# A change to a kernel

A Trainium2 kernel in Tile for eight cores. Each change is traced through the code before it is run; then its result is given, and at the end why.

## The inputs

From the reference program:

~~~python
D_MODEL = 1024
BATCH = 1
SEQ = 512
DEPTH = 1
MEM_LEN = 256
MOBA_HEADS = 8
MOBA_HEAD_DIM = 64
MOBA_BLOCK = 256
MOBA_TOPK = 3
FOX_HEADS = 8
FOX_HEAD_DIM = 64
MEM_HEADS = 4
MEM_HEAD_DIM = 128
Q_BLOCK = 128
ROPE_THETA = 500000.0
ROPE_FRACTION_DIV = 4
N_BRANCHES = 3
D_FF = ((-((-8 * D_MODEL) // 3)) + 255) // 256 * 256
NORM_EPS = 1e-6
MOBA_WIDTH = MOBA_HEADS * MOBA_HEAD_DIM
FOX_WIDTH = FOX_HEADS * FOX_HEAD_DIM
MEM_WIDTH = MEM_HEADS * MEM_HEAD_DIM
IN_SIZES = (MOBA_WIDTH,) * 3 + (FOX_WIDTH,) * 3 + (FOX_HEADS, MEM_WIDTH) + (D_MODEL,) * N_BRANCHES
D_IN = sum(IN_SIZES)
kernel_name = "hybrid_moba_fox_memory_layer"
_drawn_inputs = setup_float32
def setup_float32(seed: int = 0) -> dict:
    key = jax.random.key(0)
    ks = jax.random.split(key, 24)
    L = DEPTH
    def normal(k, shape, scale):
        return jax.random.normal(k, shape, jnp.float32) * scale
    def gain(k, shape):
        return 1.0 + 0.1 * jax.random.normal(k, shape, jnp.float32)
    return {
        "x": normal(ks[0], (BATCH, SEQ, D_MODEL), 1.0),
        "mem": normal(ks[1], (BATCH, MEM_LEN, D_MODEL), 1.0),
        "g_mix": gain(ks[2], (L, D_MODEL)),
        "w_in": normal(ks[3], (L, D_MODEL, D_IN), D_MODEL ** -0.5),
        "b_forget": 4.0 + 0.5 * jax.random.normal(ks[4], (L, FOX_HEADS), jnp.float32),
        "g_q_moba": gain(ks[5], (L, MOBA_HEAD_DIM)),
        "g_k_moba": gain(ks[6], (L, MOBA_HEAD_DIM)),
        "g_q_fox": gain(ks[7], (L, FOX_HEAD_DIM)),
        "g_k_fox": gain(ks[8], (L, FOX_HEAD_DIM)),
        "g_q_mem": gain(ks[9], (L, MEM_HEAD_DIM)),
        "g_k_mem": gain(ks[10], (L, MEM_HEAD_DIM)),
        "g_mem": gain(ks[11], (L, D_MODEL)),
        "w_mem_kv": normal(ks[12], (L, D_MODEL, 2 * MEM_WIDTH), D_MODEL ** -0.5),
        "w_br_moba": normal(ks[13], (L, MOBA_WIDTH, D_MODEL), MOBA_WIDTH ** -0.5),
        "w_br_fox": normal(ks[14], (L, FOX_WIDTH, D_MODEL), FOX_WIDTH ** -0.5),
        "w_br_mem": normal(ks[15], (L, MEM_WIDTH, D_MODEL), MEM_WIDTH ** -0.5),
        "w_out": normal(ks[16], (L, D_MODEL, D_MODEL), D_MODEL ** -0.5),
        "g_ffn": gain(ks[17], (L, D_MODEL)),
        "w_gate": normal(ks[18], (L, D_MODEL, D_FF), D_MODEL ** -0.5),
        "w_up": normal(ks[19], (L, D_MODEL, D_FF), D_MODEL ** -0.5),
        "w_down": normal(ks[20], (L, D_FF, D_MODEL), D_FF ** -0.5),
    }
def setup_float32(seed=0):
    import zlib
    import numpy as np
    out = dict(_drawn_inputs(seed))
    spreads = {}
    factors = {'g_q_moba': 5.983,
     'g_k_moba': 5.891,
     'g_q_fox': 4.584,
     'g_k_fox': 4.977,
     'g_q_mem': 8.0,
     'g_k_mem': 8.0,
     'g_mem': 6.234}
    for name, (base, spread) in spreads.items():
        noise = np.random.default_rng([zlib.crc32(name.encode()), seed]).standard_normal(out[name].shape)
        drawn = base * np.exp(spread * noise) if base else spread * noise
        out[name] = jnp.asarray(drawn.astype(out[name].dtype))
    for name, factor in factors.items():
        out[name] = (out[name] * factor).astype(out[name].dtype)
    return out
def setup_inputs():
    return {k: jnp.asarray(v).astype(jnp.bfloat16) for k, v in setup_float32(0).items()}
~~~

## The kernel

This version passes the check below. Parts that the changes do not touch are left out, as marked.

~~~python
from contextlib import ExitStack
import ml_dtypes
import numpy as np
from concourse import mybir, bass
bf = mybir.dt.bfloat16
f32 = mybir.dt.float32
AF = mybir.ActivationFunctionType
OP = mybir.AluOpType
AX = mybir.AxisListType
G = [list(range(8))]
ALL = ("core_a", "core_b", "hbm")
EPS = 1e-6
def input_shard_spec():
    return {
        "w_br_moba": (None, None, ALL),
        "w_br_fox": (None, None, ALL),
        "w_br_mem": (None, None, ALL),
        "w_out": (None, None, ALL),
        "w_gate": (None, None, ALL),
        "w_up": (None, None, ALL),
        "w_down": (None, ALL, None),
    }
def kernel(tc, ins, outs):
    _body(tc, ins, outs)
def _body(tc, ins, outs):
    nc = tc.nc
    V, S, P, T = nc.vector, nc.scalar, nc.gpsimd, nc.tensor
    x, mem, w = ins["x"], ins["mem"], ins["w_in"]
    out = outs[0]
    S.preload_act_table_set("natural_log_exp_and_others")
    def after(a, *bs):
        for b in bs:
            tc.add_manual_dep(a.ins, b.ins.name, mybir.DependencyInfo(mybir.DependencyClass.NoSync, mybir.DependencyReason.DATA),
                              reason="engine order")
    ii = np.arange(128)
    cb = np.zeros((128, 5, 128), np.float32)
    cb[:, 0] = np.eye(128)
    cb[:, 1] = (ii[:, None] <= ii[None, :]) * -1.0
    cb[:, 2] = -1.0
    cb[:, 3] = (ii[None, :] > ii[:, None]) * -1e30
    cb[:, 4] = 2 * np.eye(128)
    inv = 1.0 / (500000.0 ** (np.arange(8) * 2.0 / 16))
    ang = (np.arange(512)[:, None] * inv[None, :])
    cf = np.zeros((128, 2, 4, 16), np.float32)
    for t in range(4):
        a = ang[t * 128:(t + 1) * 128]
        cf[:, 0, t] = np.concatenate([np.cos(a), np.cos(a)], 1)
        cf[:, 1, t] = np.concatenate([np.sin(a), -np.sin(a)], 1)
    cbd = nc.inline_tensor(cb.reshape(128, 640).astype(ml_dtypes.bfloat16))
    cfd = nc.inline_tensor(cf.reshape(128, 128))
    es = ExitStack()
    sb = es.enter_context(tc.sbuf_pool(name="sb", bufs=1))
    wk = es.enter_context(tc.sbuf_pool(name="wk", bufs=2))
    w1 = es.enter_context(tc.sbuf_pool(name="w1", bufs=1))
    banks = [es.enter_context(tc.psum_pool(name=f"bank{i}", bufs=1)) for i in range(8)]
    def bank(i, shape, dt=f32):
        return banks[i].tile(shape, dt, name=f"b{i}", tag="b")
    yall = [sb.tile([128, 8, 256], bf, name=f"yall{c}") for c in range(2)]
    ycall = sb.tile([128, 8, 256], bf, name="ycall")
    mall = [sb.tile([128, 8, 128], bf, name=f"ma{c}") for c in range(4)]
    x2all = [sb.tile([128, 8, 128], bf, name=f"xa{c}") for c in range(4)]
    drs = [sb.tile([128, 8, 128], bf, name=f"dr{rt}") for rt in range(4)]
    fas = [sb.tile([128, 8, 128], bf, name=f"fa{rt}") for rt in range(4)]
    kvall = sb.tile([128, 8, 384], bf, name="kvall")
    every = [kvall, *yall, *yall, drs[3], fas[3], ycall, *mall, *x2all, *drs, *fas]
    cc = es.enter_context(tc.collective(replica_groups=G, shared_outs=[e[:] for e in every], sems=len(every)))
    left = list(cc.sems)
    def bcast(dst, src, pat, kind="repeat"):
        r = left.pop(0)
        inc = cc.remote_dma_broadcast_einops(dst, src, remote_sem=r, **{kind: pat})
        cc.wait_inc(r, inc, acquire=[dst])
    idt = sb.tile([128, 128], bf, name="idt")
    S.dma_start(out=idt[:], in_=cbd[:, 0:128])
    cbt = sb.tile([128, 4, 128], bf, name="cbt")
    idb, tri, triones, msk, id2 = idt[:], cbt[:, 0, :], cbt[:, 0:2, :], cbt[:, 2, :], cbt[:, 3, :]
    m1 = cbt[:, 1, :]
    xs = [sb.tile([128, 1024], bf, name=f"xs{t}") for t in range(4)]
    ms = sb.tile([128, 1024], bf, name="ms")
    wq = [sb.tile([128, 8, 194 - 2 * b], bf, name=f"wq{b}") for b in range(2)]
    V.memset(wq[0][:, :, 193:194], 0.0)
    wmk = sb.tile([128, 8, 128], bf, name="wmk")
    wmv = sb.tile([128, 8, 128], bf, name="wmv")
    wc = sb.tile([128, 8, 128], bf, name="wc")
    def cols(src, o, n):
        return src[0, :, bass.ds(o, n)].rearrange("(k p) c -> p k c", p=128)
    def load_x(t):
        nc.sync.dma_start(out=xs[t][:], in_=x[0, 128 * t:128 * t + 128, :])
    load_x(0)
    load_x(1)
    load_x(2)
    pid = nc.sync.partition_id()
    pidv = nc.vector.partition_id()
    h2 = pid // 2
    for b in range(2):
        if b == 1:
            nc.sync.dma_start(out=wq[0][:, :, 192:193], in_=cols(w, pid + 3072, 1))
        for j in range(3):
            nc.sync.dma_start(out=wq[1 - b][:, :, j * 64:j * 64 + 64],
                              in_=cols(w, pid * 64 + (b * 3 + j) * 512, 64))
    bfo = sb.tile([128, 1], bf, name="bfo")
    nc.sync.dma_start(out=bfo[:], in_=ins["b_forget"][0:1, bass.ds(pid, 1)].to_broadcast([128, 1]))
    cft = sb.tile([128, 2, 4, 16], f32, name="cft")
    nc.sync.dma_start(out=cft[:].rearrange("p a b c -> p (a b c)"), in_=cfd[:, :])
    grope = sb.tile([128, 2, 16], bf, name="grope")
    nc.sync.dma_start(out=grope[:, 0, :], in_=ins["g_q_moba"][0:1, 0:16].to_broadcast([128, 16]))
    nc.sync.dma_start(out=grope[:, 1, :], in_=ins["g_k_moba"][0:1, 0:16].to_broadcast([128, 16]))
    nc.sync.dma_start(out=wmk[:], in_=cols(ins["w_mem_kv"], h2 * 128, 128))
    load_x(3)
    nc.sync.dma_start(out=ms[:], in_=mem[0, bass.ds((pid % 2) * 128, 128), :])
    nc.sync.dma_start(out=wc[:], in_=cols(w, h2 * 128 + 3080, 128))
    nc.sync.dma_start(out=cbt[:].rearrange("p a b -> p (a b)"), in_=cbd[:, 128:640])
    gmemb = sb.tile([128, 2, 128], bf, name="gmemb")
    nc.sync.dma_start(out=gmemb[:, 0, :], in_=ins["g_q_mem"][0:1, :].to_broadcast([128, 128]))
    nc.sync.dma_start(out=gmemb[:, 1, :], in_=ins["g_k_mem"][0:1, :].to_broadcast([128, 128]))
    nc.sync.dma_start(out=wmv[:], in_=cols(ins["w_mem_kv"], h2 * 128 + 512, 128))
    grA = sb.tile([16, 128], bf, name="grA")
    S.dma_start(out=grA[0:8, :], in_=ins["g_mix"][0].rearrange("(k p) -> k p", p=128))
    S.dma_start(out=grA[8:16, :], in_=ins["g_mem"][0].rearrange("(k p) -> k p", p=128))
    grB = sb.tile([10, 128], bf, name="grB")
    P.dma_start(out=grB[0:1, 64:128], in_=ins["g_q_moba"][0:1, :])
    P.dma_start(out=grB[0:1, 0:64], in_=ins["g_q_fox"][0:1, :])
    P.dma_start(out=grB[1:2, 64:128], in_=ins["g_k_moba"][0:1, :])
    P.dma_start(out=grB[1:2, 0:64], in_=ins["g_k_fox"][0:1, :])
    P.dma_start(out=grB[2:10, :], in_=ins["g_ffn"][0].rearrange("(k p) -> k p", p=128))
    wg = sb.tile([128, 8, 384], bf, name="wg")
    for b in range(3):
        nc.sync.dma_start(out=wg[:, :, b * 128:b * 128 + 128],
                          in_=w[0, :, bass.ds(pid * 128 + 3592 + 1024 * b, 128)].rearrange("(k p) c -> p k c", p=128))
    wbr = sb.tile([128, 8, 128], bf, name="wbr")
    wbc = sb.tile([128, 4, 128], bf, name="wbc")
    xoT = sb.tile([128, 4, 128], bf, name="xoT")
    wo = sb.tile([128, 8, 128], bf, name="wo")
    wgu = sb.tile([128, 2, 8, 352], bf, name="wgu")
    wdn = sb.tile([128, 3, 1024], bf, name="wdn")
    def load_late():
        nc.sync.dma_start(out=wgu[:, 0], in_=ins["w_gate"][0].rearrange("(k p) c -> p k c", p=128))
        nc.sync.dma_start(out=wbr[64:128], in_=ins["w_br_moba"][0].rearrange("(r d) c -> d r c", d=64))
        nc.sync.dma_start(out=wbr[0:64], in_=ins["w_br_fox"][0].rearrange("(r d) c -> d r c", d=64))
        nc.sync.dma_start(out=wbc[:], in_=ins["w_br_mem"][0].rearrange("(r d) c -> d r c", d=128))
        nc.sync.dma_start(out=wo[:], in_=ins["w_out"][0].rearrange("(r d) c -> d r c", d=128))
    def load_up():
        nc.sync.dma_start(out=wgu[:, 1], in_=ins["w_up"][0].rearrange("(k p) c -> p k c", p=128))
    def load_wdn():
        nc.sync.dma_start(out=wdn[:, 0:2, :], in_=ins["w_down"][0, 0:256, :].rearrange("(k p) c -> p k c", p=128))
        nc.sync.dma_start(out=wdn[0:96, 2, :], in_=ins["w_down"][0, 256:352, :])
    with tc.manual_schedule():
        wz = sb.tile([128, 512], bf, name="wz")
        V.memset(wz[:], 0.0)
        ones = sb.tile([128, 1], bf, name="ones")
        V.memset(ones[:], 1.0)
        sel = sb.tile([33, 128], bf, name="sel")
        V.memset(sel[:], 0.0)
        V.memset(sel[0:1, :], 1.0)
        V.memset(sel[32:33, :], 1.0)
        cka = sb.tile([33, 512], bf, name="cka")
        V.memset(cka[:], 0.0)
        halfp = sb.tile([128, 1], f32, name="halfp")
        V.memset(halfp[:], -0.5)
        epst = sb.tile([128, 1], f32, name="epst")
        V.memset(epst[:], EPS)
        one1 = sb.tile([128, 1], f32, name="one1")
        V.memset(one1[:], 1.0)
        def warm(n):
            d = bank(7, [128, 512])
            for _ in range(n):
                T.matmul(d[:], lhsT=wz[:, 0:128], rhs=wz[:], start=True, stop=True)
        own = sb.tile([128, 1], bf, name="own")
        V.tensor_copy(own[:], wz[:, bass.ds(pidv % 2, 1)])
        warm(6)
        gT = sb.tile([128, 26], f32, name="gT")
        gqk = sb.tile([128, 128], f32, name="gqk")
        ropeC = sb.tile([128, 4, 2, 16], f32, name="ropeC")
        ropeS = sb.tile([128, 4, 2, 16], f32, name="ropeS")
        gqc = sb.tile([128, 1], f32, name="gqc")
        gkc = sb.tile([128, 1], f32, name="gkc")
        stat = sb.tile([128, 8, 3], f32, name="stat")
        xT = sb.tile([128, 4, 8, 128], bf, name="xT")
        mT = sb.tile([128, 1, 8, 128], bf, name="mT")
        def stats(i, src):
            sq = w1.tile([128, 1024], bf, name="sqj")
            S.activation(sq[:], src, AF.Square, accum_out=stat[:, i, 0:1])
        def rstat_eps(i, n):
            V.tensor_scalar(stat[:, i:i + n, 2], stat[:, i:i + n, 0], EPS / 1024, EPS * EPS, OP.mult, OP.add)
        def rstat(i, n, eps=True):
            if eps:
                rstat_eps(i, n)
            S.activation(stat[:, i:i + n, 1], stat[:, i:i + n, 0], AF.Ln, bias=epst[:], scale=1.0 / 1024)
            S.activation(stat[:, i:i + n, 1], stat[:, i:i + n, 1], AF.Exp, scale=-0.5)
        tps = {}
        fillers = []
        def gap():
            if fillers:
                fillers.pop(0)()
        def transp(key, src, b):
            tps[key] = tp = bank(b, [128, 8, 128], bf)
            for k in range(8):
                T.transpose(tp[:, k, :], src[:, k * 128:k * 128 + 128], idb)
        qT = [sb.tile([128, 2, 128], bf, name=f"qT{t}") for t in range(2)]
        kT = sb.tile([128, 4, 128], bf, name="kT")
        vv = [sb.tile([128, 2, 64], bf, name=f"vv{t}") for t in range(4)]
        lfh = sb.tile([128, 4], bf, name="lfh")
        lfl = sb.tile([128, 4], bf, name="lfl")
        ymf = [sb.tile([128, 256], bf, name=f"ymf{c}") for c in range(2)]
        def heads(pj):
            return pj[:, 0:512].rearrange("p (b c) -> p b c", b=2)
        class Pair:
            def __init__(self, p):
                self.p = p
                self.pj = [None, None]
            def proj(self, i, b):
                if self.pj[i] is None:
                    self.pj[i] = bank(2 * self.p + i, [128, 512])
                n = 193 - b
                for k in range(8):
                    T.matmul(self.pj[i][:, 256 * b:256 * b + n], lhsT=xT[:, 2 * self.p + i, k, :], rhs=wq[b][:, k, 0:n],
                             start=(k == 0), stop=(k == 7))
            def norm_sq(self, i):
                if i == 0:
                    self.sq = w1.tile([128, 2, 4, 64], f32, name="sqq")
                S.activation(self.sq[:, i].rearrange("p (b s) d -> p b (s d)", b=2), heads(self.pj[i])[:, :, 0:128], AF.Square)
            def norm_ss(self):
                p, pj = self.p, self.pj
                ps = slice(2 * p, 2 * p + 2)
                ss = wk.tile([128, 2, 4], f32, name="ss")
                V.tensor_reduce(ss[:].rearrange("p t a -> p (t a)"), self.sq[:].rearrange("p t a d -> p (t a) d"), axis=AX.X, op=OP.add)
                gap()
                V.scalar_tensor_tensor(ss[:], ss[:], 1.0 / 64, stat[:, ps, 2].unsqueeze(2).to_broadcast([128, 2, 4]), OP.mult, OP.add)
                self.sc = wk.tile([128, 2, 4], f32, name="sc")
                S.activation(self.sc[:], ss[:], AF.Ln)
                S.activation(self.sc[:], self.sc[:], AF.Exp, scale=-0.5)
            def forget(self, mid=None):
                p, pj = self.p, self.pj
                ps = slice(2 * p, 2 * p + 2)
                self.z = wk.tile([128, 2], f32, name="z")
                self.fa = wk.tile([128, 2], f32, name="fa")
                for i in range(2):
                    V.scalar_tensor_tensor(self.z[:, i:i + 1], pj[i][:, 192:193], stat[:, 2 * p + i, 1:2], bfo[:], OP.mult, OP.add)
                if mid is not None:
                    mid()
                gap()
                V.scalar_tensor_tensor(self.fa[:], self.z[:], -1.0, self.z[:], OP.mult, OP.min)
                S.activation(self.fa[:], self.fa[:], AF.Exp)
                S.activation(self.fa[:], self.fa[:], AF.Ln, bias=one1[:])
            def scale(self):
                p, pj, sc = self.p, self.pj, self.sc
                self.qk = qk = wk.tile([128, 2, 2, 2, 64], bf, name="qk")
# ... lines 247 to 250 left out
                ra = w1.tile([128, 2, 2, 2, 16], f32, name="ra")
# ... lines 252 to 258 left out
            def lf(self):
                p, fa, z = self.p, self.fa, self.z
                V.scalar_tensor_tensor(fa[:], z[:], 0.0, fa[:], OP.min, OP.subtract)
                gap()
                V.tensor_copy(lfh[:, 2 * p:2 * p + 2], fa[:])
                gap()
                V.tensor_tensor(lfl[:, 2 * p:2 * p + 2], fa[:], lfh[:, 2 * p:2 * p + 2], OP.subtract)
            def vals(self):
                for i in range(2):
                    S.activation(vv[2 * self.p + i][:], heads(self.pj[i])[:, :, 128:192], AF.Copy, scale=stat[:, 2 * self.p + i, 1:2])
            def turn(self, bk, bq):
                p, qk = self.p, self.qk
                tk, tq = bank(bk, [128, 2, 128], bf), bank(bq, [128, 2, 128], bf)
                for s, d in ((1, tk), (0, tq)):
                    for i in range(2):
                        T.transpose(d[:, i, :], qk[:, i, s].rearrange("p b d -> p (b d)"), idb)
                V.tensor_scalar(kT[:, 2 * p:2 * p + 2, :], tk[:], gkc[:], None, OP.mult)
                S.activation(qT[p][:], tq[:], AF.Copy, scale=gqc[:])
            def cums(self, b):
                p = self.p
                self.ck = ck = bank(b, [33, 2, 128])
                for i, (rhs, dst) in enumerate(((triones, ck[:]), (tri, ck[:, 1, :]))):
                    for l in (lfh, lfl):
                        T.matmul(dst, lhsT=l[:, 2 * p + i:2 * p + i + 1].to_broadcast([128, 33]), rhs=rhs,
                                 start=(i == 0 and l is lfh), stop=(i == 1 and l is lfl))
            def cums_hi(self):
                p, ck = self.p, self.ck
                c0 = slice(256 * p, 256 * p + 256)
                self.ckf = ckf = ck[:].rearrange("p a b -> p (a b)")
                self.tb = tb = wk.tile([33, 256], bf, name="tb")
                if p == 0:
                    S.copy(tb[32:33], ckf[32:33])
                    S.copy(cka[0:1, c0], ckf[0:1])
                else:
                    S.activation(tb[32:33], ckf[32:33], AF.Identity, bias=cbase[32:33])
                    S.activation(cka[0:1, c0], ckf[0:1], AF.Identity, bias=cbase[0:1])
            def cums_lo(self):
                c0 = slice(256 * self.p, 256 * self.p + 256)
                if self.p == 0:
                    V.tensor_tensor(cka[32:33, c0], self.ckf[32:33], self.tb[32:33], OP.subtract)
                    V.tensor_copy(cbase[:], self.ckf[:, 255:256])
                else:
                    V.scalar_tensor_tensor(cka[32:33, c0], self.ckf[32:33], cbase[32:33], self.tb[32:33], OP.add, OP.subtract)
        cbase = sb.tile([33, 1], f32, name="cbase")
        class Attn:
            def __init__(self, t, *bs, pr=None):
                self.t, self.n, self.bs = t, 128 * (t + 1), bs
                self.nm = w1.tile([128, 2], f32, name=f"nm{t}")
                self.rs = w1.tile([128, 2], f32, name=f"rs{t}")
                self.pr = sb.tile([128, 2, 128 * (t + 1)], bf, name=f"pr{t}") if pr is None else pr
                self.s = [None, None]
            def scores(self, part=False):
                t, n = self.t, self.n
                self.s = [bank(b, [128, n])[:] for b in self.bs]
                for h in (1, 0):
                    T.matmul(self.s[h], lhsT=qT[t // 2][h * 64:h * 64 + 64, t % 2, :],
                             rhs=kT[h * 64:h * 64 + 64, 0:t + 1, :].rearrange("p a b -> p (a b)"), start=True, stop=False)
                for h in (1, 0):
                    T.matmul(self.s[h][:, n - 128:n], lhsT=idb, rhs=msk, start=False, stop=(h == 1))
                if not part:
                    self.scores_b()
            def scores_b(self):
                T.matmul(self.s[0], lhsT=sel[:], rhs=cka[:, 0:self.n], start=False, stop=True)
            def top(self, hs=(1, 0)):
                for h in hs:
                    V.tensor_reduce(self.nm[:, h:h + 1], self.s[h], axis=AX.X, op=OP.max, negate=True)
            def exp(self, hs=(1, 0)):
                for h in hs:
                    S.activation(self.pr[:, h, :], self.s[h], AF.Exp, bias=self.nm[:, h:h + 1], accum_out=self.rs[:, h:h + 1])
            def inv(self):
                self.ri = sb.tile([128, 2], f32, name=f"ri{self.t}")
                V.reciprocal(self.ri[:], self.rs[:])
            def diag(self, E):
                self.dg = sb.tile([128, 2, 128], bf, name=f"dg{self.t}")
                for h in (1, 0):
                    if E is S:
                        S.activation(self.dg[:, h, :], idb, AF.Copy, scale=self.ri[:, h:h + 1])
                    else:
                        V.tensor_scalar(self.dg[:, h, :], idb, self.ri[:, h:h + 1], None, OP.mult)
            def turn(self, *bs):
                t = self.t
                self.pt = [None, None]
                if len(bs) == 1:
                    self.one = bank(bs[0], [128, 2, t + 1, 128])
                    self.pt = [self.one[:, 0], self.one[:, 1]]
                else:
                    self.one = None
                    self.pt = [bank(b, [128, t + 1, 128])[:] for b in bs]
                for h in (1, 0):
                    for j in range(t + 1):
                        T.matmul(self.pt[h][:, j, :], lhsT=self.pr[:, h, j * 128:j * 128 + 128], rhs=self.dg[:, h, :], start=True, stop=True)
            def evac(self, act=True):
                p = sb.tile([128, 2, self.t + 1, 128], bf, name=f"ptb{self.t}")
                self.pts = [p[:, 0], p[:, 1]]
                if self.one is not None:
                    (S.copy if act else V.tensor_copy)(p[:], self.one[:])
                else:
                    q = sb.tile([128, self.t + 1, 128], bf, name=f"pta{self.t}")
                    self.pts[1] = q[:]
                    (S.copy if act else V.tensor_copy)(q[:], self.pt[1])
                    S.copy(p[:, 0], self.pt[0])
            def pv(self, b):
                t = self.t
                self.y = y = bank(b, [128, 128])
                for h in (1, 0):
                    for j in range(t + 1):
                        T.matmul(y[h * 64:h * 64 + 64, :], lhsT=vv[j][:, h, :], rhs=self.pts[h][:, j], start=(j == 0), stop=(j == t))
            def done(self):
                t = self.t
                ts = slice((t % 2) * 128, (t % 2) * 128 + 128)
                V.tensor_copy(ymf[t // 2][:, ts], self.y[:])
                bcast(yall[t // 2][:, :, ts], ymf[t // 2][:, ts], "R p f -> S p R f")
        wkl = sb.tile([128, 8, 128], bf, name="wkl")
        wcl = sb.tile([128, 8, 128], bf, name="wcl")
        wkh = sb.tile([128, 8, 128], bf, name="wkh")
        wch = sb.tile([128, 8, 128], bf, name="wch")
        xhT = sb.tile([128, 2, 8, 128], bf, name="xhT")
        ftmp = [sb.tile([128, 8, 128], f32, name=f"ftmp{i}") for i in range(2)]
        def fold1(src, go, tmp):
            P.tensor_tensor(tmp[:], src[:], gT[:, go:go + 8].unsqueeze(2).to_broadcast([128, 8, 128]), OP.mult)
        def fold2(tmp, hi, lo):
            for ks in (slice(0, 4), slice(4, 8)):
                P.tensor_tensor(lo[:, ks], tmp[:, ks], hi[:, ks], OP.subtract)
        hv = pidv % 2
        kv = sb.tile([128, 384], bf, name="kv")
        kown = sb.tile([128, 2, 384], bf, name="kown")
        yc = sb.tile([128, 256], bf, name="yc")
        class Mem:
            def __init__(self):
                self.pj = {}
                self.kl = sb.tile([128, 2, 128], bf, name="kl")
                self.hi, self.lo = [sb.tile([128, 2, 128], bf, name=f"hl{n}") for n in "ab"]
            def proj(self, g, b, i, lo, ks=range(8)):
                if (g, i) not in self.pj:
                    if g == 0:
                        self.kvb = bank(b, [128, 2, 128])
                    self.pj[g, i] = bank(b, [128, 128])[:] if g else self.kvb[:, 0]
                src, hl = ((mT, (wkh, wkl)), (xhT, (wch, wcl)))[g]
                for k in ks:
                    T.matmul(self.pj[g, i], lhsT=src[:, i, k, :], rhs=hl[lo][:, k, :], start=(k == 0 and not lo), stop=(k == 7 and lo == 1))
            def projv(self, b):
                self.pvv = self.kvb[:, 1]
                for k in range(8):
                    T.matmul(self.pvv, lhsT=mT[:, 0, k, :], rhs=wmv[:, k, :], start=(k == 0), stop=(k == 7))
            def vals(self):
                S.activation(kv[:, 256:384], self.pvv, AF.Copy, scale=self.ksc[:, 1:2])
            def knorm_sq(self):
                self.ksq = w1.tile([128, 128], f32, name="ksq")
                self.kss = w1.tile([128, 2], f32, name="kss")
                S.activation(self.ksq[:], self.pj[0, 0], AF.Square, accum_out=self.kss[:, 0:1])
            def knorm_eps(self):
                rstat_eps(4, 1)
                V.tensor_scalar(self.kss[:, 1:2], stat[:, 4, 0:1], 1.0 / 1024, EPS, OP.mult, OP.add)
            def knorm(self):
                V.scalar_tensor_tensor(self.kss[:, 0:1], self.kss[:, 0:1], 1.0 / 128, stat[:, 4, 2:3], OP.mult, OP.add)
                self.ksc = w1.tile([128, 2], f32, name="ksc")
                S.activation(self.ksc[:], self.kss[:], AF.Ln)
                S.activation(self.ksc[:], self.ksc[:], AF.Exp, scale=-0.5)
            def kfin(self):
                kf = self.ksq
                V.scalar_tensor_tensor(self.kl[:, 0], self.pj[0, 0], self.ksc[:, 0:1], gqk[:], OP.mult, OP.mult)
                V.scalar_tensor_tensor(kf[:], self.pj[0, 0], self.ksc[:, 0:1], gqk[:], OP.mult, OP.mult)
                gap()
                V.tensor_tensor(self.kl[:, 1], kf[:], self.kl[:, 0], OP.subtract)
            def kturn(self, b):
                self.ktt = bank(b, [128, 2, 128], bf)
                for j in range(2):
                    T.transpose(self.ktt[:, j], self.kl[:, j], idb)
            def kevac(self):
                V.tensor_copy(kv[:, 0:256].rearrange("p (a b) -> p a b", a=2), self.ktt[:])
                bcast(kvall[:], kv[:], "R p f -> S p R f")
            def kget(self):
                V.tensor_copy(kown[:], kvall[:, bass.ds((pidv // 2) * 2, 2), :])
            def norm_sq(self):
                self.ss = w1.tile([128, 2], f32, name="ssm")
                for i in range(2):
                    sq = w1.tile([128, 128], f32, name="sqm")
                    S.activation(sq[:], self.pj[1, i], AF.Square, accum_out=self.ss[:, i:i + 1])
            def norm_ss(self):
                ss = self.ss
                V.scalar_tensor_tensor(ss[:], ss[:], 1.0 / 128, stat[:, 5:7, 2], OP.mult, OP.add)
                self.sc = w1.tile([128, 2], f32, name="scm")
                S.activation(self.sc[:], ss[:], AF.Ln)
                S.activation(self.sc[:], self.sc[:], AF.Exp, scale=-0.5)
            def high(self):
                for i in range(2):
                    S.copy(self.hi[:, i], self.pj[1, i])
            def low(self):
                for i in range(2):
                    V.tensor_tensor(self.lo[:, i], self.pj[1, i], self.hi[:, i], OP.subtract)
            def turn(self, b):
                self.tt = bank(b, [128, 2, 2, 128], bf)
                for j, s_ in enumerate((self.hi, self.lo)):
                    for i in range(2):
                        T.transpose(self.tt[:, j, i, :], s_[:, i, :], idb)
            def evac(self):
                t2 = sb.tile([128, 2, 2, 128], bf, name="hlt")
                V.tensor_copy(t2[:], self.tt[:])
                self.qh, self.ql = t2[:, 0], t2[:, 1]
            def scores(self, b, t):
                if t == 0:
                    self.s = [None, None]
                    self.mx, self.nm, self.rs = [w1.tile([128, 2], f32, name=f"{n}m") for n in ("mx", "nm", "rs")]
                    self.pr = w1.tile([128, 2, 256], bf, name="prm")
                self.s[t] = s = bank(b, [128, 256])
                for n, (q, k) in enumerate(((self.qh, 0), (self.qh, 1), (self.ql, 0))):
                    T.matmul(s[:], lhsT=q[:, t, :], rhs=kown[:, :, k * 128:k * 128 + 128], start=(n == 0), stop=(n == 2))
            def top(self, t):
                V.tensor_reduce(self.mx[:, t:t + 1], self.s[t][:], axis=AX.X, op=OP.max)
            def neg(self, t):
                V.scalar_tensor_tensor(self.nm[:, t:t + 1], self.mx[:, t:t + 1], -1.0, self.sc[:, t:t + 1], OP.mult, OP.mult)
            def exp(self, t):
                S.activation(self.pr[:, t], self.s[t][:], AF.Exp, bias=self.nm[:, t:t + 1], scale=self.sc[:, t:t + 1],
                             accum_out=self.rs[:, t:t + 1])
            def diag(self):
                ri = wk.tile([128, 2], f32, name="ri")
                V.reciprocal(ri[:], self.rs[:])
                gap()
                self.dg = w1.tile([128, 2, 128], bf, name="dgm")
                for t in range(2):
                    V.tensor_scalar(self.dg[:, t, :], idb, ri[:, t:t + 1], None, OP.mult)
            def pturn(self, b):
                self.pt = pt = bank(b, [128, 2, 256])
                for t in range(2):
                    for j in range(2):
                        T.matmul(pt[:, j, t * 128:t * 128 + 128], lhsT=self.pr[:, t, j * 128:j * 128 + 128], rhs=self.dg[:, t, :],
                                 start=True, stop=True)
            def pevac(self):
                self.pts = w1.tile([128, 2, 256], bf, name="ptsm")
                V.tensor_copy(self.pts[:], self.pt[:])
            def out(self, b):
                self.y = y = bank(b, [128, 256])
                for j in range(2):
                    T.matmul(y[:], lhsT=kown[:, j, 256:384], rhs=self.pts[:, j, :], start=(j == 0), stop=(j == 1))
        rb = sb.tile([128, 4], bf, name="rb")
        rbc = sb.tile([128, 512], f32, name="rbc")
        th = [sb.tile([128, 3, 256], bf, name=f"th{c}") for c in range(2)]
        gas = {}
        def rows_r(b):
            rbp = bank(b, [128, 512])
            for t in range(4):
                T.matmul(rbp[:, t * 128:t * 128 + 128], lhsT=rb[:, t:t + 1].to_broadcast([128, 128]), rhs=idb, start=True, stop=True)
            return lambda: S.copy(rbc[:], rbp[:])
        def fold_wg(b):
            P.tensor_tensor(wg[:, :, b * 128:b * 128 + 128], wg[:, :, b * 128:b * 128 + 128],
                            gT[:, 0:8].unsqueeze(2).to_broadcast([128, 8, 128]), OP.mult)
        def fold_wgu(i):
            for k in (0, 4):
                P.tensor_tensor(wgu[:, i, k:k + 4, :], wgu[:, i, k:k + 4, :],
                                gT[:, 18 + k:22 + k].unsqueeze(2).to_broadcast([128, 4, 352]), OP.mult)
        pefill = []
        complete = set()
        def pgap(n=1):
            for _ in range(n):
                if pefill:
                    pefill.pop(0)()
        def gate(b, c, bk):
            def mm(k):
                if k == 0:
                    gas[b, c] = bk[:, b % 2 if b < 2 else c]
                if k == 7:
                    complete.add((b, c))
                T.matmul(gas[b, c], lhsT=wg[:, k, b * 128:b * 128 + 128], rhs=xT[:, 2 * c:2 * c + 2, k, :], start=(k == 0), stop=(k == 7))
            pefill.extend([lambda k=k: mm(k) for k in range(8)])
        def gate_mul(b, c):
            while (b, c) not in complete:
                pgap()
            gs = w1.tile([128, 256], bf, name=f"gs{b}{c}")
            V.tensor_tensor(gs[:], gas[b, c], rbc[:, 256 * c:256 * c + 256], OP.mult)
            gas[b, c] = gs
        def gate_act(b, c):
            S.activation(th[c][:, b, :], gas[b, c][:], AF.Tanh, scale=0.5)
        mms, zs, zcs = {}, {}, {}
        def branch(c, b0, b1):
            z = [bank(b0, [128, 256]), bank(b1, [128, 256])]
            for r in range(8):
                for h in range(2):
                    T.matmul(z[h][:], lhsT=wbr[h * 64:h * 64 + 64, r, :], rhs=yall[c][h * 64:h * 64 + 64, r, :],
                             start=(r == 0), stop=(r == 7))
            zs[c] = z
        def branch_mul(c):
            z = zs[c]
            mm = [wk.tile([128, 256], bf, name=f"mm{b}") for b in range(3)]
            V.scalar_tensor_tensor(mm[0][:], th[c][:, 0, :], 1.0, z[1][:], OP.add, OP.mult)
            V.scalar_tensor_tensor(mm[1][:], th[c][:, 1, :], 1.0, z[0][:], OP.add, OP.mult)
            V.tensor_tensor(mm[2][:], mm[0][:], mm[1][:], OP.add)
            mms[c] = mm[2]
        FF = ((0, 128), (128, 128), (256, 96))
        rsl = [slice(rt * 128, rt * 128 + 128) for rt in range(4)]
        st = [dict() for _ in range(4)]
        r2 = [sb.tile([128, 1], f32, name=f"r2{rt}") for rt in range(4)]
        x2o = [sb.tile([128, 128], bf, name=f"x2o{c}") for c in range(4)]
        def merge(c, b):
            zc = bank(b, [128, 2, 128])
            for t in range(2):
                for r in range(4):
                    T.matmul(zc[:, t, :], lhsT=wbc[:, r, :], rhs=ycall[:, 2 * r + c, t * 128:t * 128 + 128], start=(r == 0), stop=(r == 3))
                zcs[2 * c + t] = zc[:, t, :]
        def merge_mul(rt):
            c, t = rt // 2, rt % 2
            m2 = wk.tile([128, 128], bf, name="m2")
            V.scalar_tensor_tensor(m2[:], th[c][:, 2, t * 128:t * 128 + 128], 1.0, zcs[rt], OP.add, OP.mult)
            mg = sb.tile([128, 128], bf, name=f"mg{rt}")
            V.tensor_tensor(mg[:], m2[:], mms[c][:, t * 128:t * 128 + 128], OP.add)
            bcast(mall[rt][:], mg[:], "R p f -> S p R f")
        def proj_out(rt, b):
            xp = bank(b, [128, 128])
            for r in range(8):
                T.matmul(xp[:], lhsT=wo[:, r, :], rhs=mall[rt][:, r, :], start=(r == 0), stop=(r == 7))
            V.scalar_tensor_tensor(x2o[rt][:], xp[:], 0.5, xoT[:, rt, :], OP.mult, OP.add)
            bcast(x2all[rt][:], x2o[rt][:], "R p f -> S p R f")
        def sq2(rt):
            st[rt]["sq"] = sq = wk.tile([128, 8, 128], bf, name="sq2")
            V.tensor_tensor(sq[:], x2all[rt][:], x2all[rt][:], OP.mult)
        def sums(rt, b):
            sq = st[rt]["sq"]
            ssp = bank(b, [128, 1])
            for k in range(8):
                T.matmul(ssp[:], lhsT=sq[:, k, :], rhs=ones[:], start=(k == 0), stop=(k == 7))
            rr = r2[rt][:]
            V.tensor_scalar(rr, ssp[:], 1.0 / 1024, EPS, OP.mult, OP.add)
            P.tensor_tensor(rr, rr, halfp[:], OP.pow)
        def up(rt, i, b, mid=None):
            st[rt][i] = gu = bank(b, [128, 352])
            for k in range(8):
                if k == 6 and mid is not None:
                    mid()
                T.matmul(gu[:], lhsT=x2all[rt][:, k, :], rhs=wgu[:, i, k, :], start=(k == 0), stop=(k == 7))
        def silu(rt):
            st[rt]["sg"] = sg = wk.tile([128, 352], bf, name="sg")
            S.activation(sg[:], st[rt][0][:], AF.Silu, scale=r2[rt][:])
        def mul(rt):
            st[rt]["act"] = act = wk.tile([128, 352], bf, name="act")
            V.scalar_tensor_tensor(act[:], st[rt][1][:], r2[rt][:], st[rt]["sg"][:], OP.mult, OP.mult)
        def turn(rt, b):
            act = st[rt]["act"]
            ta = bank(b, [128, 3, 128], bf)
            for i, (o, n) in enumerate(FF):
                T.transpose(ta[0:n, i, :], act[:, o:o + n], idb)
            st[rt]["aT"] = aT = wk.tile([128, 3, 128], bf, name="aT")
            S.copy(aT[:, 0:2, :], ta[:, 0:2, :])
            S.copy(aT[0:96, 2, :], ta[0:96, 2, :])
        def down(rt, *bs, mid=None):
            aT = st[rt]["aT"]
            db = wk.tile([128, 8, 128], bf, name="db")
# ... lines 604 to 618 left out
        def down_halves(rt, *bs):
            aT = st[rt]["aT"]
            for j, b in enumerate(bs):
                cs = slice(j * 64, j * 64 + 64)
                dn = bank(b, [128, 8, 64])
                for i, (o, n) in enumerate(FF):
                    T.matmul(dn[:], lhsT=aT[0:n, i, :], rhs=wdn[0:n, i, :].rearrange("p (a b) -> p a b", a=8)[:, :, cs],
                             start=(i == 0), stop=(i == 2))
                db = wk.tile([128, 8, 64], bf, name=f"dbh{j}")
                S.copy(db[:], dn[:])
                bcast(drs[rt][:, :, cs], db[:], "R p S f -> S p R f", "rearrange")
        def fin_halves(rt, b):
            for j in range(2):
                cs = slice(j * 64, j * 64 + 64)
                fo = bank(b + j, [128, 64])
                T.matmul(fo[:], lhsT=x2o[rt][:], rhs=idb[:, cs], start=True, stop=False)
                for r in range(8):
                    T.matmul(fo[:], lhsT=idb, rhs=drs[rt][:, r, cs], start=False, stop=(r == 7))
                fs = wk.tile([128, 64], bf, name=f"fsh{j}")
                V.tensor_copy(fs[:], fo[:])
                bcast(fas[rt][:, :, cs], fs[:], "R p f -> S p R f")
            nc.sync.dma_start(out=out[0, rt * 128:rt * 128 + 128, :], in_=fas[rt][:].rearrange("p a b -> p (a b)"))
        def fin_own(rt, b):
            fo = bank(b, [128, 128])
            T.matmul(fo[:], lhsT=x2o[rt][:], rhs=idb, start=True, stop=True)
            S.copy(ftmp[rt][:, 7], fo[:])
        def fin_v(rt):
# ... lines 646 to 651 left out
            fs = wk.tile([128, 128], bf, name=f"fs{rt}")
            V.tensor_tensor(fs[:], t1, t2[:, 1], OP.add)
            bcast(fas[rt][:], fs[:], "R p f -> S p R f")
            nc.sync.dma_start(out=out[0, rt * 128:rt * 128 + 128, :], in_=fas[rt][:].rearrange("p a b -> p (a b)"))
        def fin(rt, b):
            fo = bank(b, [128, 128])
            T.matmul(fo[:], lhsT=x2o[rt][:], rhs=idb, start=True, stop=False)
            for r in range(8):
                T.matmul(fo[:], lhsT=idb, rhs=drs[rt][:, r, :], start=False, stop=(r == 7))
            fs = wk.tile([128, 128], bf, name="fs")
            V.tensor_copy(fs[:], fo[:])
            bcast(fas[rt][:], fs[:], "R p f -> S p R f")
            nc.sync.dma_start(out=out[0, rt * 128:rt * 128 + 128, :], in_=fas[rt][:].rearrange("p a b -> p (a b)"))
        transp("x0", xs[0], 4)
        stats(0, xs[0][:])
        gps = bank(6, [128, 16], bf)
        T.transpose(gps[:], grA[:], idb[0:16, 0:16])
        transp("x1", xs[1], 5)
        transp("x2", xs[2], 3)
# ... lines 671 to 678 left out
        gX = [sb.tile([128, 8, 128], bf, name=f"gX{i}") for i in range(2)]
        for i in range(2):
            P.tensor_copy(gX[i][:], gT[:, 8 * i:8 * i + 8].unsqueeze(2).to_broadcast([128, 8, 128]))
        pa, pb = Pair(0), Pair(1)
        def fold_wq(b, c0, c1, ks=slice(0, 8)):
            n = ks.stop - ks.start
            V.tensor_tensor(wq[b][:, ks, c0:c1], wq[b][:, ks, c0:c1],
                            gT[:, ks].unsqueeze(2).to_broadcast([128, n, c1 - c0]), OP.mult)
# ... lines 687 to 689 left out
        fold_wq(1, 128, 192, slice(4, 8))
        pa.proj(0, 1)
        pa.proj(1, 1)
        pb.proj(0, 1)
        fold_wq(0, 192, 193)
        for j in range(3):
            V.tensor_tensor(wq[0][:, :, j * 64:j * 64 + 64], wq[0][:, :, j * 64:j * 64 + 64], gX[0][:, :, 0:64], OP.mult)
        pa.proj(0, 0)
        pa.norm_sq(0)
        pa.proj(1, 0)
        gps2 = bank(7, [128, 10], bf)
        T.transpose(gps2[:], grB[:], idb[0:10, 0:10])
        pa.norm_sq(1)
        for i in range(2):
            for tab, k in ((ropeC, 0), (ropeS, 1)):
                V.tensor_tensor(tab[:, :, i, :], cft[:, k, :, :], grope[:, i, :].unsqueeze(1).to_broadcast([128, 4, 16]), OP.mult)
        fold1(wmk, 8, ftmp[0])
        V.tensor_tensor(wkh[:], wmk[:], gX[1][:], OP.mult)
        pb.proj(0, 0)
        stats(3, xs[3][:])
        pa.norm_ss()
        V.tensor_copy(gT[:, 16:26], gps2[:])
        V.tensor_scalar(gqc[:], gT[:, 16:17], 0.125, None, OP.mult)
        V.tensor_copy(gkc[:], gT[:, 17:18])
        V.memset(gqc[64:80, :], 0.125)
        V.memset(gkc[64:80, :], 1.0)
        transp("x3", xs[3], 5)
        V.tensor_copy(xT[:, 3], tps["x3"][:])
        transp("m", ms, 6)
        fillers += [lambda: V.tensor_copy(mT[:, 0], tps["m"][:])]
        fillers += [lambda: V.tensor_tensor(wch[:], wc[:], gX[0][:], OP.mult)]
        pa.scale()
        fold2(ftmp[0], wkh, wkl)
        stats(4, ms[:])
        pa.vals()
        rstat(2, 2)
        pb.norm_sq(0)
        pb.proj(1, 1)
        pb.proj(1, 0)
        pb.norm_sq(1)
        V.tensor_copy(rb[:], stat[:, 0:4, 1])
        for k in range(4):
            S.activation(wmv[:, k], wmv[:, k], AF.Copy, scale=gT[:, 8 + k:9 + k])
        for i in range(2):
            V.tensor_copy(xhT[:, i:i + 1], xT[:, bass.ds(hv * 2 + i, 1)])
        fillers += [lambda: V.tensor_scalar(gqk[:], gmemb[:, 0, :], 128 ** -0.5, None, OP.mult)]
        fillers += [lambda: V.tensor_tensor(gqk[:], gqk[:], gmemb[:, 1, :], OP.mult)]
        pa.forget()
        pb.norm_ss()
        m = Mem()
        m.proj(0, 5, 0, 0)
        m.proj(0, 5, 0, 1)
        m.knorm_sq()
        m.knorm_eps()
        pa.turn(4, 6)
        S_rbc = rows_r(7)
        S_rbc()
        V.tensor_tensor(wmv[:, 4:8], wmv[:, 4:8], gX[1][:, 4:8], OP.mult)
        fillers += [m.knorm]
        pb.scale()
        pa.lf()
        m.proj(1, 1, 0, 0)
        m.proj(1, 0, 1, 0)
        m.projv(5)
        m.vals()
        fold1(wc, 0, ftmp[1])
        fold2(ftmp[1], wch, wcl)
        for b in range(3):
            fold_wg(b)
        for ks in (range(0, 4), range(4, 8)):
            m.proj(1, 1, 0, 1, ks)
            m.proj(1, 0, 1, 1, ks)
        m.norm_sq()
        pb.turn(6, 7)
        pa.cums(4)
        m.kfin()
        g01 = bank(7, [128, 2, 256])
        gate(0, 0, g01)
        gate(1, 0, g01)
        g2 = bank(0, [128, 2, 256])
        gate(2, 0, g2)
        gate(2, 1, g2)
        V.tensor_copy(stat[:, 5:7, 2], stat[:, bass.ds(hv * 2, 2), 2])
        pa.cums_hi()
        pgap(4)
        m.kturn(5)
        m.norm_ss()
        m.kevac()
        m.high()
        pb.forget(pb.vals)
        pa.cums_lo()
        V.memset(wgu[0:1, 0, 0, 0:1], 0.0)
        load_late()
        fold_wgu(0)
        a0, a1, a2, a3 = Attn(0, 4, 5), Attn(1, 3, 6), Attn(2, 4, 5), Attn(3, 6, 2, pr=gX[1][:].rearrange("p (h a) b -> p h (a b)", h=2))
        pgap(4)
        a0.scores()
        m.low()
        pb.lf()
        pgap(3)
        m.turn(6)
        pb.cums(2)
        pgap(3)
        a0.top()
        m.evac()
        pgap(6)
        a0.exp()
        a1.scores(True)
        pb.cums_hi()
        a0.inv()
        m.kget()
        pb.cums_lo()
        a0.diag(S)
        m.scores(1, 0)
        a1.scores_b()
        m.scores(2, 1)
        a1.top((1,))
        m.top(0)
        a1.top((0,))
        m.neg(0)
        m.top(1)
        a1.exp((1,))
        a0.turn(5)
        a0.evac()
        m.exp(0)
        m.neg(1)
        a1.exp((0,))
        m.exp(1)
        a2.scores()
        a1.inv()
        a1.diag(V)
        a0.pv(3)
        m.diag()
        a1.turn(6)
        a1.evac()
        a0.done()
        m.pturn(1)
        a2.top((1,))
        pgap(3)
        m.pevac()
        a1.pv(3)
        a2.exp((1,))
        m.out(1)
        a1.done()
        V.tensor_copy(yc[:], m.y[:])
        bcast(ycall[:], yc[:], "R p f -> S p R f")
        V.memset(wgu[0:1, 1, 0, 0:1], 0.0)
        load_up()
        fold_wgu(1)
        a2.top((0,))
        gate_mul(0, 0)
        a3.scores()
        pgap(1)
        a2.exp((0,))
        a3.top((1,))
        pre = S.preload_act_table_set("exp_and_others")
        gate_mul(1, 0)
        gate_mul(2, 0)
        a2.inv()
        a2.diag(V)
        for b in range(3):
            gate_act(b, 0)
        a3.exp((1,))
        branch(0, 3, 4)
        branch_mul(0)
        a3.top((0,))
        a3.exp((0,))
        a2.turn(5, 1)
        a2.evac()
        merge(0, 7)
        merge_mul(0)
        merge_mul(1)
        g11 = bank(1, [128, 2, 256])
        gate(0, 1, g11)
        gate(1, 1, g11)
        pgap(11)
        a2.pv(3)
        a3.inv()
        a3.diag(V)
        a2.done()
        V.tensor_copy(xoT[:], xT[:, :, bass.ds(pidv, 1), :].rearrange("p t o c -> p t (o c)"))
        a3.turn(2, 6)
        a3.evac()
        pgap(5)
        proj_out(0, 5)
        proj_out(1, 4)
        gate_mul(0, 1)
        gate_mul(1, 1)
        gate_act(0, 1)
        gate_act(1, 1)
        a3.pv(3)
        a3.done()
        V.memset(wdn[0:1, 0, 0:1], 0.0)
        load_wdn()
        gate_mul(2, 1)
        gate_act(2, 1)
        pre = S.preload_act_table_set("silu_and_others")
        up(0, 0, 3)
        sq2(0)
        sq2(1)
        branch(1, 2, 6)
        branch_mul(1)
        merge(1, 5)
        merge_mul(2)
        merge_mul(3)
        up(0, 1, 0)
        fin_own(0, 2)
        fin_own(1, 6)
        sums(0, 7)
        sums(1, 1)
        up(1, 0, 5)
        silu(0)
        mul(0)
        proj_out(2, 2)
        proj_out(3, 6)
        turn(0, 1)
        up(1, 1, 4)
        silu(1)
        sq2(2)
        mul(1)
        down(0, 2, 6)
        sq2(3)
        turn(1, 1)
        up(2, 0, 3)
        sums(2, 7)
        down(1, 5, 4)
        fin_v(0)
# ... lines 917 to 919 left out
        sums(3, 7)
        up(3, 0, 2, mid=lambda: turn(2, 1))
        silu(3)
        up(3, 1, 6)
        fin_v(1)
        mul(3)
        down(2, 3, 0, mid=lambda: turn(3, 5))
        down_halves(3, 4, 1)
        fin(2, 2)
# ... lines 929 to 931 left out
~~~

## The check

Each version is built for the chip and then run in the instruction-level simulator with its race detector on. The run must end, and the outputs must be finite and agree with the reference within bounds. A version can fail by a data race, a semaphore race, a deadlock, NaN or inf, wrong values, a read of memory that it has not written, or a refusal by the build. The simulator fills memory that was never written with NaN and refuses most reads of bytes that still belong to an earlier tile. Tile gives a tile its slot at its first write; tiles of one tag take their slots in the order in which the code first writes them, while other ready work may be reordered; a deadlock over slots is found when the kernel is built.

## Change 1, to the kernel above

~~~diff
--- before.py
+++ after.py
@@ -33,12 +33,11 @@
             tc.add_manual_dep(a.ins, b.ins.name, mybir.DependencyInfo(mybir.DependencyClass.NoSync, mybir.DependencyReason.DATA),
                               reason="engine order")
     ii = np.arange(128)
-    cb = np.zeros((128, 5, 128), np.float32)
+    cb = np.zeros((128, 4, 128), np.float32)
     cb[:, 0] = np.eye(128)
     cb[:, 1] = (ii[:, None] <= ii[None, :]) * -1.0
     cb[:, 2] = -1.0
     cb[:, 3] = (ii[None, :] > ii[:, None]) * -1e30
-    cb[:, 4] = 2 * np.eye(128)
     inv = 1.0 / (500000.0 ** (np.arange(8) * 2.0 / 16))
     ang = (np.arange(512)[:, None] * inv[None, :])
     cf = np.zeros((128, 2, 4, 16), np.float32)
@@ -46,7 +45,7 @@
         a = ang[t * 128:(t + 1) * 128]
         cf[:, 0, t] = np.concatenate([np.cos(a), np.cos(a)], 1)
         cf[:, 1, t] = np.concatenate([np.sin(a), -np.sin(a)], 1)
-    cbd = nc.inline_tensor(cb.reshape(128, 640).astype(ml_dtypes.bfloat16))
+    cbd = nc.inline_tensor(cb.reshape(128, 512).astype(ml_dtypes.bfloat16))
     cfd = nc.inline_tensor(cf.reshape(128, 128))
     es = ExitStack()
     sb = es.enter_context(tc.sbuf_pool(name="sb", bufs=1))
@@ -71,9 +70,8 @@
         cc.wait_inc(r, inc, acquire=[dst])
     idt = sb.tile([128, 128], bf, name="idt")
     S.dma_start(out=idt[:], in_=cbd[:, 0:128])
-    cbt = sb.tile([128, 4, 128], bf, name="cbt")
-    idb, tri, triones, msk, id2 = idt[:], cbt[:, 0, :], cbt[:, 0:2, :], cbt[:, 2, :], cbt[:, 3, :]
-    m1 = cbt[:, 1, :]
+    cbt = sb.tile([128, 3, 128], bf, name="cbt")
+    idb, tri, triones, msk = idt[:], cbt[:, 0, :], cbt[:, 0:2, :], cbt[:, 2, :]
     xs = [sb.tile([128, 1024], bf, name=f"xs{t}") for t in range(4)]
     ms = sb.tile([128, 1024], bf, name="ms")
     wq = [sb.tile([128, 8, 194 - 2 * b], bf, name=f"wq{b}") for b in range(2)]
@@ -108,7 +106,7 @@
     load_x(3)
     nc.sync.dma_start(out=ms[:], in_=mem[0, bass.ds((pid % 2) * 128, 128), :])
     nc.sync.dma_start(out=wc[:], in_=cols(w, h2 * 128 + 3080, 128))
-    nc.sync.dma_start(out=cbt[:].rearrange("p a b -> p (a b)"), in_=cbd[:, 128:640])
+    nc.sync.dma_start(out=cbt[:].rearrange("p a b -> p (a b)"), in_=cbd[:, 128:512])
     gmemb = sb.tile([128, 2, 128], bf, name="gmemb")
     nc.sync.dma_start(out=gmemb[:, 0, :], in_=ins["g_q_mem"][0:1, :].to_broadcast([128, 128]))
     nc.sync.dma_start(out=gmemb[:, 1, :], in_=ins["g_k_mem"][0:1, :].to_broadcast([128, 128]))
@@ -128,15 +126,15 @@
                           in_=w[0, :, bass.ds(pid * 128 + 3592 + 1024 * b, 128)].rearrange("(k p) c -> p k c", p=128))
     wbr = sb.tile([128, 8, 128], bf, name="wbr")
     wbc = sb.tile([128, 4, 128], bf, name="wbc")
+    nc.sync.dma_start(out=wbr[64:128], in_=ins["w_br_moba"][0].rearrange("(r d) c -> d r c", d=64))
+    nc.sync.dma_start(out=wbr[0:64], in_=ins["w_br_fox"][0].rearrange("(r d) c -> d r c", d=64))
+    nc.sync.dma_start(out=wbc[:], in_=ins["w_br_mem"][0].rearrange("(r d) c -> d r c", d=128))
     xoT = sb.tile([128, 4, 128], bf, name="xoT")
     wo = sb.tile([128, 8, 128], bf, name="wo")
     wgu = sb.tile([128, 2, 8, 352], bf, name="wgu")
     wdn = sb.tile([128, 3, 1024], bf, name="wdn")
     def load_late():
         nc.sync.dma_start(out=wgu[:, 0], in_=ins["w_gate"][0].rearrange("(k p) c -> p k c", p=128))
-        nc.sync.dma_start(out=wbr[64:128], in_=ins["w_br_moba"][0].rearrange("(r d) c -> d r c", d=64))
-        nc.sync.dma_start(out=wbr[0:64], in_=ins["w_br_fox"][0].rearrange("(r d) c -> d r c", d=64))
-        nc.sync.dma_start(out=wbc[:], in_=ins["w_br_mem"][0].rearrange("(r d) c -> d r c", d=128))
         nc.sync.dma_start(out=wo[:], in_=ins["w_out"][0].rearrange("(r d) c -> d r c", d=128))
     def load_up():
         nc.sync.dma_start(out=wgu[:, 1], in_=ins["w_up"][0].rearrange("(k p) c -> p k c", p=128))
@@ -773,64 +771,60 @@
         pa.cums_hi()
         pgap(4)
         m.kturn(5)
+        m.high()
         m.norm_ss()
         m.kevac()
-        m.high()
+        pa.cums_lo()
+        m.low()
         pb.forget(pb.vals)
-        pa.cums_lo()
         V.memset(wgu[0:1, 0, 0, 0:1], 0.0)
         load_late()
         fold_wgu(0)
         a0, a1, a2, a3 = Attn(0, 4, 5), Attn(1, 3, 6), Attn(2, 4, 5), Attn(3, 6, 2, pr=gX[1][:].rearrange("p (h a) b -> p h (a b)", h=2))
         pgap(4)
         a0.scores()
-        m.low()
+        pgap(2)
+        m.turn(1)
+        a1.scores()
         pb.lf()
-        pgap(3)
-        m.turn(6)
         pb.cums(2)
-        pgap(3)
         a0.top()
         m.evac()
+        a1.top()
         pgap(6)
         a0.exp()
-        a1.scores(True)
+        a1.exp()
         pb.cums_hi()
         a0.inv()
+        a0.diag(V)
         m.kget()
-        pb.cums_lo()
-        a0.diag(S)
-        m.scores(1, 0)
-        a1.scores_b()
-        m.scores(2, 1)
-        a1.top((1,))
-        m.top(0)
-        a1.top((0,))
-        m.neg(0)
-        m.top(1)
-        a1.exp((1,))
         a0.turn(5)
         a0.evac()
+        m.scores(1, 0)
+        m.scores(4, 1)
+        a1.inv()
+        m.top(0)
+        m.top(1)
+        m.neg(0)
+        m.neg(1)
+        a1.diag(V)
+        pgap(2)
         m.exp(0)
-        m.neg(1)
-        a1.exp((0,))
         m.exp(1)
+        pb.cums_lo()
+        a0.pv(3)
+        a1.turn(6)
+        a0.done()
+        a1.evac()
         a2.scores()
-        a1.inv()
-        a1.diag(V)
-        a0.pv(3)
         m.diag()
-        a1.turn(6)
-        a1.evac()
-        a0.done()
         m.pturn(1)
+        a1.pv(3)
+        m.pevac()
         a2.top((1,))
-        pgap(3)
-        m.pevac()
-        a1.pv(3)
-        a2.exp((1,))
         m.out(1)
         a1.done()
+        a2.exp((1,))
         V.tensor_copy(yc[:], m.y[:])
         bcast(ycall[:], yc[:], "R p f -> S p R f")
         V.memset(wgu[0:1, 1, 0, 0:1], 0.0)
~~~

### Trace

1. The diff, hunk by hunk.
 - `cb` goes from 5 slabs to 4, and `2 * np.eye(128)` is dropped.
 - `cbd` becomes 128x512.
 - `cbt` becomes `[128, 3, 128]`, and the names `id2` and `m1` go.
 - The DMA into `cbt` reads columns 128:512.
 - The loads of `wbr` (two halves) and `wbc` move out of `load_late` to just after the `wg` loads on the SP queue.
 - In the schedule, `m.high`, `m.low`, `pa.cums_lo` and `pb.cums_lo` move.
 - `m.turn(6)` becomes `m.turn(1)`.
 - `a1.scores(True)` plus `a1.scores_b()` becomes one `a1.scores()`, issued earlier.
 - `a0.diag(S)` becomes `a0.diag(V)`.
 - `m.scores(2, 1)` becomes `m.scores(4, 1)`.
 - The `pgap` counts change, and the a0, a1 and m stages are reordered.

2. Constants. 4*128 = 512 matches the reshape. The slice 128:512 is 384 columns, and `cbt` flattened is 3*128 = 384. `tri` is slab 0 (cb 1), `triones` is slabs 0:2 (cb 1 and 2), and `msk` is slab 2 (cb 3, the -1e30 mask). Each name keeps its values. `idb` still comes from `idt`, columns 0:128.

3. Does anything still use `id2` or `m1`? No printed line does. Printed identity uses are all `idb`, and the ones vector is `ones`. Several line ranges are left out, among them parts of `scale`, `down` and `fin_v`, so those cannot be checked. No printed line points to a use.

4. Early weight loads. `wbr[64:128]`, `wbr[0:64]` and `wbc` are `sb` tiles with names of their own, in a pool with one slot per name, so no earlier tile holds those bytes. Shapes: `w_br_moba` per core is 512x128, giving d=64, r=8, c=128 against `wbr[64:128]`. `wbc` has d=128, r=4. The tiles are made two lines before the DMAs. The first readers are the matmuls in `branch(0, 3, 4)` and `merge(0, 7)`, and Tile orders them behind the DMA writes. Were these loads held back by a memset? The memset touches only `wgu[0:1, 0, 0, 0:1]`. It held them through the SP queue, for timing, and nothing else wrote their destinations. `wo` and `wgu` stay in `load_late`.

5. `m.high` and `m.low`. `high` writes `hi` from `pj[1, 0]` (bank 1) and `pj[1, 1]` (bank 0). `low` reads the same two banks and `hi`. `high` still precedes `low`, and both follow the last `m.proj(1, ..., 1, ks)`. VectorE subtracts one PSUM and one SBUF input, so it has a single PSUM operand. `m.norm_ss` needs `self.ss` and `stat[:, 5:7, 2]`, both written earlier.

6. Bank 0 and the gate queue. Could `g2` take bank 0 before `low` has read it? The queue holds 32 matmuls: (0,0) is 1-8, (1,0) is 9-16, (2,0) is 17-24, (2,1) is 25-32. New pops: 4 after `cums_hi`, 4 before `a0.scores` (8), 2 (10), 6 (16), 2 (18). Item 17, the first write of bank 0, comes in the `pgap(2)` after `a1.diag(V)`, long after `low`. The old tile's readers all stand earlier, so no slot cycle forms there.

7. Gate completion. After the `pgap(1)` behind `a3.scores`, 19 are popped. `gate_mul(0, 0)` and `gate_mul(1, 0)` need 16, already done. `gate_mul(2, 0)` loops `while (b, c) not in complete` and pops 20 to 24. The old counts were 4+4+3+3+6+3+1 = 24 at that point. Both leave the 8 items of (2,1), so `pgap(11)` later meets the same list. The matmul of item 25 has `start=True` in bank 0, and the (2,0) group has ended, so clearing the bits costs nothing. The Trainium skill says `first_mm` clears bits and not data.

8. Bank 1. The order is: `pj[1, 0]` (last read in `low`), `m.turn(1)` (`tt`, read by `m.evac`), `m.scores(1, 0)` (read by `m.top(0)` and `m.exp(0)`), `m.pturn(1)` (read by `m.pevac`), `m.out(1)` (read by the `yc` copy), then `a2.turn(5, 1)` and `g11`. In the new text `m.evac` stands before `m.scores(1, 0)`, `m.exp(0)` before `m.pturn(1)`, and `m.pevac` before `m.out(1)`. Each release precedes the next first write.

9. Banks 4 and 5.
 - Bank 4: pa's `ck` is read by `pa.cums_hi` and `pa.cums_lo`, both ahead of `a0.scores`. `a0.s[0]` is read by `a0.top` and `a0.exp`. Then `m.scores(4, 1)` writes the bank, read by `m.top(1)` and `m.exp(1)`. Then `a2.scores` takes it, after `m.exp(1)`.
 - Bank 5: `ktt` is read by `m.kevac` before `a0.scores`. `a0.s[1]` is read by `a0.exp`, then `a0.turn(5)` by `a0.evac`, then `a2.scores`.
 Was `m.scores(4, 1)` placed over live data? `a0.exp()` covers both heads and stands above it.

10. Banks 2, 3 and 6.
 - Bank 3 held `pb.pj[1]`, last read in `pb.forget(pb.vals)`, which precedes the earlier `a1.scores()`. `a1.exp()` releases it before `a0.pv(3)`, and `a0.done()` releases that before `a1.pv(3)`.
 - Bank 6 held `pb.turn`'s `tk`, evacuated inside `turn`. `m.turn` no longer uses it. `a1.s[1]` is read by `a1.exp`, then `a1.turn(6)` follows, evacuated by `a1.evac` before `a3.scores`.
 - Bank 2: `pb.pj[0]` was last read in `pb.forget`, then `pb.cums(2)` is read by `pb.cums_hi` and the later `pb.cums_lo`. The next writer is `a3.scores`, which comes after.

11. Does `a1.scores()` read `cka` too early? With `n` = 256 it reads `cka[:, 0:256]`. Row 0 comes from `pa.cums_hi`, row 32 from `pa.cums_lo`, and the other rows from the memset. pa's two calls precede it, and pb writes columns 256:512 only. The three-matmul groups keep their flags: h=1 stops at the mask, h=0 at `scores_b`.

12. `pb.cums_lo` is later. It reads `cbase` (written only by `pa.cums_lo`), `tb[32:33]` from `pb.cums_hi`, and bank 2. Its output columns 256:512 are first read by `a2.scores` (n = 384), a few lines below it. `pb.cums_hi` on ScalarE needs `cbase`, and `pa.cums_lo` stands far above.

13. Attention inputs.
 - a0: `inv`, `diag(V)`, `turn(5)`, `evac`, `pv(3)`, `done` keep their order. `diag(V)` is a bf16 SBUF `tensor_scalar` with an fp32 `[P, 1]` scalar, the same form a1 uses.
 - a1: `top`, `exp`, `inv`, `diag`, `turn`, `evac`, `pv`.
 - m: `kget` precedes both `scores`, `evac` precedes them, and `neg` follows each `top` and `sc`. `exp` for both t precedes `diag`, which precedes `pturn`.
 `vv` for t < 2 comes from `pa.vals`.

14. Broadcast semaphores. `left.pop(0)` runs at code order: `kevac`, `a0.done`, `a1.done`, `ycall`. That sequence is unchanged, and no destination is written twice. `m.kget` still follows the `wait_inc` on `kvall`.

15. `gap()` calls moved with `pb.forget`, `pb.lf` and `m.diag`. The last filler is `m.knorm`, which `m.vals` needs for `ksc` before the changed region starts. The list is therefore empty here, and the moves shift nothing.

16. Weighing. The riskiest new access is `m.scores(4, 1)` taking bank 4 between `a0` and `a2`. It is closed by `a0.exp()` above it and `m.exp(1)` before `a2.scores()`. Next is `g2` over bank 0, closed by `m.low()` ahead of item 17. The leftover doubt is an unseen use of a removed name. The forecast is that the version passes.

Verdict before the run: it passes the check (chance of passing: 91 in 100).

### Result

The version passed the check.

## Why change 1 passed

A near version deadlocked:

~~~text
concourse.bass_interp.DeadlockException: Deadlock detected!
Tile b2_753 (needed by I-754, InstMatmult from kernel.py::463) is waiting for a slot of tag 'b' of pool 'bank2' (bufs=1); all of that tag's slots are held by b2_710.
If the tiles on a line above must be live at the same time, raise bufs= for their tag or give some of them another tag.
Core 0, ins I-755, InstMatmult from kernel.py::463 deadlocked waiting for instruction I-754, InstMatmult from kernel.py::463 to start in instruction I-755
Core 0, ins I-756, InstMatmult from kernel.py::463 deadlocked waiting for instruction I-755, InstMatmult from kernel.py::463 to start in instruction I-756
[cut]
~~~

From that version to this one:

~~~diff
--- before.py
+++ after.py
@@ -802,5 +802,5 @@
         a0.evac()
         m.scores(1, 0)
-        m.scores(2, 1)
+        m.scores(4, 1)
         a1.inv()
         m.top(0)
~~~

The place most likely to break is the PSUM bank that takes the second memory score tile, because the change moves `pb.cums_lo()` below `m.exp(1)`.

`pb.cums(2)` puts `ck` in bank 2, and `pb.cums_lo` is its last reader, on VectorE. In the near version `m.scores(2, 1)` stands above that reader. Its first matmul needs the only slot of bank 2, and the message says that slot is held by `b2_710`. That is `ck`, the last tile that the code writes in bank 2 before that score tile. The release waits for `pb.cums_lo`. In the code's order, which `tc.manual_schedule()` appears to keep, `m.top(1)` comes ahead of it on VectorE, and `m.top(1)` reads what `m.scores(2, 1)` has not written. The cycle closes. The message shows the slot wait and TensorE's queue behind it; the VectorE half follows from the code.

`m.scores(4, 1)` avoids this. Bank 4 holds `a0.s[0]`, whose readers `a0.top()` and `a0.exp()` both stand above it. `m.exp(1)` then precedes `a2.scores()`, which takes bank 4 next. The kernel before the change could use bank 2, since `pb.cums_lo()` stood above `m.scores(2, 1)`.

The rule, one slot per bank released after its last reader, comes from `bufs=1` and the message.

On a chip. No chip run of this version is shown, and a pass in the simulator leaves that open.

The trace in hindsight. The forecast was right. Steps 9 and 10 decided it: bank 4 is free after `a0.exp()`, and bank 2 stays held until the later `pb.cums_lo`. Step 16 named the same access as the riskiest.

Step 11 is false in "The three-matmul groups keep their flags: h=1 stops at the mask": head 1 has two matmuls (scores, mask), and only head 0 has three. Its conclusion about the flags stands.

The pop counts in steps 6 and 7 recount correctly: 4, 8, 10, 16, 18, 19, against 24 before.

Step 3 left open an unseen use of `id2` or `m1`; the run passed, so no such use breaks the build. Step 15 holds although some `gap()` calls of `scale` are left out: `gap` pops from the front, `m.knorm` is the last printed entry, and `m.vals` reads the `ksc` that only `m.knorm` makes.

To carry over. When a change under `tc.manual_schedule()` moves the last reader of a single-slot PSUM tile later, check that no tile of the same bank is first written above it and read earlier on that reader's engine.
